# Product order of the last unit in the gate/up Winograd schedule, and the place of its second-half up sum on the vector engine

A Trainium2 kernel in raw Bass, reviewed for correctness before it was run.

## The reference

~~~python
import math
import jax, jax.numpy as jnp
from jax import lax
import numpy as np
D_MODEL = 1024
BATCH = 1
SEQ = 512
DEPTH = 1
HEAD_DIM = 64
MOBA_HEADS = D_MODEL // (2 * HEAD_DIM)
DIFF_HEADS = D_MODEL // (4 * HEAD_DIM)
MOBA_WIDTH = MOBA_HEADS * HEAD_DIM
DIFF_QK_WIDTH = DIFF_HEADS * 2 * HEAD_DIM
DIFF_V_DIM = 2 * HEAD_DIM
DIFF_WIDTH = DIFF_HEADS * DIFF_V_DIM
MIX_WIDTH = MOBA_WIDTH + DIFF_WIDTH
IN_PROJ_WIDTH = 3 * MOBA_WIDTH + 2 * DIFF_QK_WIDTH + DIFF_WIDTH
MOBA_BLOCK = 256
MOBA_TOPK = 3
MOBA_QCHUNK = 32
DENSE_QBLOCK = 128
FFN_HIDDEN = ((8 * D_MODEL + 3 * 256 - 1) // (3 * 256)) * 256
ROPE_THETA = 10000.0
RMS_EPS = 1e-6
kernel_name = "hymba_moba_diffattn_swiglu"
def rms_norm(x, gain):
    xf = x.astype(jnp.float32)
    xf = xf * lax.rsqrt(jnp.mean(xf * xf, axis=-1, keepdims=True) + RMS_EPS)
    return (xf * gain.astype(jnp.float32)).astype(x.dtype)
def rope_tables(seq, dim):
    inv = 1.0 / (ROPE_THETA ** (jnp.arange(0, dim, 2, dtype=jnp.float32) / dim))
    ang = jnp.arange(seq, dtype=jnp.float32)[:, None] * inv[None, :]
    ang = jnp.concatenate([ang, ang], axis=-1)
    return jnp.cos(ang), jnp.sin(ang)
def apply_rope(x, cos, sin):
    half = x.shape[-1] // 2
    rot = jnp.concatenate([-x[..., half:], x[..., :half]], axis=-1)
    return (x.astype(jnp.float32) * cos + rot.astype(jnp.float32) * sin).astype(x.dtype)
def moba_attention(q, k, v):
    B, H, S, D = q.shape
    s_pad = -(-S // MOBA_BLOCK) * MOBA_BLOCK
    pad = ((0, 0), (0, 0), (0, s_pad - S), (0, 0))
    q, k, v = jnp.pad(q, pad), jnp.pad(k, pad), jnp.pad(v, pad)
    nb = s_pad // MOBA_BLOCK
    top_k = min(MOBA_TOPK, nb)
    scale = D ** -0.5
    kb = k.reshape(B, H, nb, MOBA_BLOCK, D)
    vb = v.reshape(B, H, nb, MOBA_BLOCK, D)
    k_mean = jnp.mean(kb.astype(jnp.float32), axis=3).astype(k.dtype)
    b_ix = jnp.arange(B)[:, None, None, None]
    h_ix = jnp.arange(H)[None, :, None, None]
    C = MOBA_QCHUNK
    def chunk(c):
        start = c * C
        blk = start // MOBA_BLOCK
        qc = lax.dynamic_slice_in_dim(q, start, C, axis=2)
        gate = jnp.einsum('bhqd,bhnd->bhqn', qc, k_mean).astype(jnp.float32)
        gate = jnp.where(jnp.arange(nb) < blk, gate, -jnp.inf)
        _, sel = lax.top_k(gate, top_k)
        sel_valid = jnp.arange(top_k) < blk
        k_sel = kb[b_ix, h_ix, sel]
        v_sel = vb[b_ix, h_ix, sel]
        s_sel = jnp.einsum('bhqd,bhqrkd->bhqrk', qc, k_sel).astype(jnp.float32) * scale
        s_sel = jnp.where(sel_valid[:, None], s_sel, -jnp.inf)
        s_sel = s_sel.reshape(B, H, C, top_k * MOBA_BLOCK)
        k_own = lax.dynamic_index_in_dim(kb, blk, axis=2, keepdims=False)
        v_own = lax.dynamic_index_in_dim(vb, blk, axis=2, keepdims=False)
        s_own = jnp.einsum('bhqd,bhkd->bhqk', qc, k_own).astype(jnp.float32) * scale
        q_pos = start + jnp.arange(C)
        k_pos = blk * MOBA_BLOCK + jnp.arange(MOBA_BLOCK)
        s_own = jnp.where(k_pos[None, :] <= q_pos[:, None], s_own, -jnp.inf)
        p = jax.nn.softmax(jnp.concatenate([s_sel, s_own], axis=-1), axis=-1)
        p_sel = p[..., :top_k * MOBA_BLOCK].reshape(B, H, C, top_k, MOBA_BLOCK).astype(v.dtype)
        p_own = p[..., top_k * MOBA_BLOCK:].astype(v.dtype)
        return (jnp.einsum('bhqrk,bhqrkd->bhqd', p_sel, v_sel)
                + jnp.einsum('bhqk,bhkd->bhqd', p_own, v_own))
    outs = lax.map(chunk, jnp.arange(s_pad // C))
    out = outs.transpose(1, 2, 0, 3, 4).reshape(B, H, s_pad, D)
    return out[:, :, :S]
def diff_attention(q, k, v, lam):
    B, H, _, S, D = q.shape
    scale = D ** -0.5
    QB = DENSE_QBLOCK
    k_pos = jnp.arange(S)
    def qblock(i):
        start = i * QB
        qb = lax.dynamic_slice_in_dim(q, start, QB, axis=3)
        s = jnp.einsum('bhmqd,bhmkd->bhmqk', qb, k).astype(jnp.float32) * scale
        mask = k_pos[None, :] <= (start + jnp.arange(QB))[:, None]
        p = jax.nn.softmax(jnp.where(mask, s, -jnp.inf), axis=-1)
        a = p[:, :, 0] - lam * p[:, :, 1]
        return jnp.einsum('bhqk,bhkd->bhqd', a.astype(v.dtype), v)
    outs = lax.map(qblock, jnp.arange(S // QB))
    return outs.transpose(1, 2, 0, 3, 4).reshape(B, H, S, v.shape[-1])
def setup_inputs(seed: int = 0) -> dict:
    key = jax.random.key(seed)
    ks = jax.random.split(key, 17)
    f32 = jnp.float32
    def nrm(k, shape, scale):
        return jax.random.normal(k, shape, f32) * scale
    def gain(k, shape):
        return 1.0 + 0.02 * jax.random.normal(k, shape, f32)
    L = DEPTH
    return {
        "x": jax.random.normal(ks[0], (BATCH, SEQ, D_MODEL), f32),
        "attn_norm": gain(ks[1], (L, D_MODEL)),
        "w_in": nrm(ks[2], (L, D_MODEL, IN_PROJ_WIDTH), D_MODEL ** -0.5),
        "moba_q_norm": gain(ks[3], (L, HEAD_DIM)),
        "moba_k_norm": gain(ks[4], (L, HEAD_DIM)),
        "diff_q_norm": gain(ks[5], (L, HEAD_DIM)),
        "diff_k_norm": gain(ks[6], (L, HEAD_DIM)),
        "lambda_q1": nrm(ks[7], (L, HEAD_DIM), 0.1),
        "lambda_k1": nrm(ks[8], (L, HEAD_DIM), 0.1),
        "lambda_q2": nrm(ks[9], (L, HEAD_DIM), 0.1),
        "lambda_k2": nrm(ks[10], (L, HEAD_DIM), 0.1),
        "diff_subln": gain(ks[11], (L, DIFF_V_DIM)),
        "w_out": nrm(ks[12], (L, MIX_WIDTH, D_MODEL), MIX_WIDTH ** -0.5),
        "ffn_norm": gain(ks[13], (L, D_MODEL)),
        "w_gate": nrm(ks[14], (L, D_MODEL, FFN_HIDDEN), D_MODEL ** -0.5),
        "w_up": nrm(ks[15], (L, D_MODEL, FFN_HIDDEN), D_MODEL ** -0.5),
        "w_down": nrm(ks[16], (L, FFN_HIDDEN, D_MODEL), FFN_HIDDEN ** -0.5),
    }
def reference(x, attn_norm, w_in, moba_q_norm, moba_k_norm, diff_q_norm, diff_k_norm,
              lambda_q1, lambda_k1, lambda_q2, lambda_k2, diff_subln, w_out,
              ffn_norm, w_gate, w_up, w_down):
    B, S, _ = x.shape
    cos, sin = rope_tables(S, HEAD_DIM)
    splits = [MOBA_WIDTH, 2 * MOBA_WIDTH, 3 * MOBA_WIDTH,
              3 * MOBA_WIDTH + DIFF_QK_WIDTH, 3 * MOBA_WIDTH + 2 * DIFF_QK_WIDTH]
    for l in range(DEPTH):
        lambda_init = 0.8 - 0.6 * math.exp(-0.3 * l)
        h = rms_norm(x, attn_norm[l])
        proj = jnp.einsum('bsd,de->bse', h, w_in[l])
        mq, mk, mv, dq, dk, dv = jnp.split(proj, splits, axis=-1)
        mq = rms_norm(mq.reshape(B, S, MOBA_HEADS, HEAD_DIM), moba_q_norm[l]).transpose(0, 2, 1, 3)
        mk = rms_norm(mk.reshape(B, S, MOBA_HEADS, HEAD_DIM), moba_k_norm[l]).transpose(0, 2, 1, 3)
        mv = mv.reshape(B, S, MOBA_HEADS, HEAD_DIM).transpose(0, 2, 1, 3)
        mq, mk = apply_rope(mq, cos, sin), apply_rope(mk, cos, sin)
        moba_out = moba_attention(mq, mk, mv)
        moba_out = moba_out.transpose(0, 2, 1, 3).reshape(B, S, MOBA_WIDTH)
        dq = rms_norm(dq.reshape(B, S, DIFF_HEADS, 2, HEAD_DIM), diff_q_norm[l]).transpose(0, 2, 3, 1, 4)
        dk = rms_norm(dk.reshape(B, S, DIFF_HEADS, 2, HEAD_DIM), diff_k_norm[l]).transpose(0, 2, 3, 1, 4)
        dv = dv.reshape(B, S, DIFF_HEADS, DIFF_V_DIM).transpose(0, 2, 1, 3)
        dq, dk = apply_rope(dq, cos, sin), apply_rope(dk, cos, sin)
        lam = (jnp.exp(jnp.sum(lambda_q1[l].astype(jnp.float32) * lambda_k1[l].astype(jnp.float32)))
               - jnp.exp(jnp.sum(lambda_q2[l].astype(jnp.float32) * lambda_k2[l].astype(jnp.float32)))
               + lambda_init)
        diff_out = diff_attention(dq, dk, dv, lam)
        diff_out = rms_norm(diff_out, diff_subln[l]) * (1.0 - lambda_init)
        diff_out = diff_out.transpose(0, 2, 1, 3).reshape(B, S, DIFF_WIDTH)
        mixed = jnp.concatenate([moba_out, diff_out], axis=-1)
        x = x + jnp.einsum('bse,ed->bsd', mixed, w_out[l])
        h = rms_norm(x, ffn_norm[l])
        g = jnp.einsum('bsd,df->bsf', h, w_gate[l])
        u = jnp.einsum('bsd,df->bsf', h, w_up[l])
        x = x + jnp.einsum('bsf,fd->bsd', jax.nn.silu(g) * u, w_down[l])
    return x
_drawn_inputs = setup_inputs
def setup_inputs(seed=0):
    import zlib
    import numpy as np
    out = dict(_drawn_inputs(seed))
    spreads = {}
    factors = {'attn_norm': 2.757,
     'moba_q_norm': 8.0,
     'moba_k_norm': 8.0,
     'diff_q_norm': 4.857,
     'diff_k_norm': 4.754,
     'lambda_k1': 2.926,
     'lambda_q2': 7.528,
     'lambda_k2': 8.0,
     'diff_subln': 4.741,
     'ffn_norm': 4.152}
    for name, (base, spread) in spreads.items():
        noise = np.random.default_rng([zlib.crc32(name.encode()), seed]).standard_normal(out[name].shape)
        drawn = base * np.exp(spread * noise) if base else spread * noise
        out[name] = __import__('jax').numpy.asarray(drawn.astype(out[name].dtype))
    for name, factor in factors.items():
        out[name] = (out[name] * factor).astype(out[name].dtype)
    return out
~~~

## The kernel before

This version passed the check below.

Parts that the change does not touch are left out, as marked.

~~~python
from contextlib import ExitStack
import concourse.bass as bass
from concourse import mybir
ALU = mybir.AluOpType
ACT = mybir.ActivationFunctionType
AX = mybir.AxisListType
F32 = mybir.dt.float32
F32R = mybir.dt.float32r
U32 = mybir.dt.uint32
P = 128
SEQ = 512
D = 1024
FFN = 2816
HEAD = 64
EPS = 1e-6
BLOCK = 256
TT = SEQ // P
KT = D // P
PAIRS = 8
MOBA_PAIRS = 4
FT = FFN // P
LAMBDA_INIT = 0.8 - 0.6 * 1.0
Q_GAIN, K_GAIN = KT, KT + PAIRS
RSQRT_OPS = 9
CUBIC = 3.0 / 8.0
RSQRT_MAGIC = 0x5F3759DF
MASKED = -(2.0 ** 127)
MS_ROWS = 97
WARM = 9
IDLE = 2
VISITS = ((0, 1), (2,), (3,))
NV = len(VISITS)
FIRST_HALF, SECOND_HALF = slice(0, D // 2), slice(D // 2, D)
def score_at(qt):
    return 2 * P if qt == 0 else 0
OUT_BANKS = ((0, 1, 7, 2), (4, 5, 6, 3))
G_OUT = 3 * PAIRS
G_FFN = G_OUT + KT
G_DOWN = G_FFN + 2 * FT
TILES = G_DOWN + FT
UNITS = FT // 2
HALF = SEQ // 2
KTH = KT // 2
SLOTS = 4
assert FT % 2 == 0
assert SEQ // BLOCK == 2, "MoBA is causal attention for two blocks only"
RING3 = G_OUT + 3
LOADS_BEFORE = (RING3 // 3 + 1, RING3 // 3 + 1, RING3 // 3 + 1, 2)
assert RING3 % 4 == 3
def gate_order():
    order = [(role, 0) for role in ROLES]
    for u in range(1, UNITS):
        order += [("Q1", u)] + [("Q4", u - 1)] * (u > 1) + [("Q2", u)] + [("Q3", u - 1)] * (u > 1)
        order += [("Q6", u), ("Q5", u), ("Q7", u)]
    return order + [("Q4", UNITS - 1), ("Q3", UNITS - 1)]
ROLES = ("B11", "B21", "B12", "B22")
ORDER = gate_order()
PLACE = {q: n for n, q in enumerate(ORDER)}
PRODUCTS = len(ORDER)
AGAIN = SLOTS
FIRST = ((4, 0, 0), (4, 1, 1), (5, 0, 2), (5, 1, 3), (2, 0, 0), (2, 1, 1), (3, 0, 2), (3, 1, 3))
SUM_ORDER = [(u, n) for u in range(1, UNITS) for n in (1, 2, 3, 4)]
SUM_AT = {s: n + 1 for n, s in enumerate(SUM_ORDER)}
def done(n):
    return n + AGAIN + 1
DOWN = ("P1", "P2", "P5", "P6", "P3", "P7", "P4")
CHUNKS = (UNITS + 1) // 2
STEPS = len(DOWN) * CHUNKS
HOMES = {("B11", c): c for c in range(CHUNKS)} | {("B21", c): 6 + c for c in range(CHUNKS)} | {
    ("B22", c): (12, 13, 6, 7, 8, 9)[c] for c in range(CHUNKS)}
SUM_HALF = UNITS // 2 + 1
def step_at(q, c):
    return DOWN.index(q) * CHUNKS + c
def chunk_pairs(c):
    return min(2, UNITS - 2 * c)
def tenant(home, role):
    return 1 + (role == "B22" and home in (6, 7, 8, 9))
def build(nc, x, wt, vec, gain2, lams, ident_in, mask_in, cos_in, sin_in, out):
    with ExitStack() as ctx:
        cursor = [16512]
        def place(name, shape, dt, at=None):
            n = 4
            for s in shape[1:]:
                n *= s
            if at is None:
                at = cursor[0]
                cursor[0] += n
            return nc.alloc_sbuf_tensor_at(name, shape, dt, offset=at), at
        def sem(name):
            return ctx.enter_context(nc.semaphore(name))
        X, _ = place("residual", [P, TT, D], F32)
        RAW, _ = place("w_raw", [P, 4, D], F32)
        WH, at_wh = place("w_hi", [P, 4, D], F32R)
        WL, at_wl = place("w_lo", [P, 4, D], F32R)
        ident, _ = place("ident", [P, P], F32)
        mask, _ = place("mask", [P, P], F32)
        cosT, at_cos = place("cos", [P, SEQ], F32)
        sinT, _ = place("sin", [P, SEQ], F32)
        small, _ = place("small", [P, 256], F32)
        QG, at_tmp = place("q_gained", [P, SEQ], F32)
        QR, _ = place("q_rotated", [P, SEQ], F32)
        QS, _ = place("q_roped", [P, SEQ], F32)
        KG, _ = place("k_gained", [P, SEQ], F32)
        KR, _ = place("k_rotated", [P, SEQ], F32)
        KS, _ = place("k_roped", [P, SEQ], F32)
        VT, _ = place("v_by_dim", [P, SEQ], F32)
        C1, _ = place("q1_kept", [P, SEQ], F32, at_tmp)
        V3, _ = place("q167_kept", [P, SEQ], F32, at_tmp + 2048)
        V2A, _ = place("q16_kept_0", [P, SEQ], F32, at_tmp + 2 * 2048)
        G0, _ = place("gate_first", [P, SEQ], F32, at_tmp + 3 * 2048)
        T1, _ = place("w_sum_1", [P, D], F32, at_tmp + 4 * 2048)
        U1, _ = place("up_second", [P, SEQ], F32, at_tmp + 6 * 2048)
        WO, _ = place("w_out_parts", [P, 2, D], F32R, at_tmp)
        KB = 1024
        SHIFT = 320
        H1, r0 = place("h_parts", [P, KT, 2, SEQ], F32R)
        MIX, r1 = place("mixed_parts", [P, KT, 2, SEQ], F32R)
        SC, _ = place("h2_sum_parts", [P, 5, 2, KTH, HALF], F32R, r0 + SHIFT)
        LATE = [place(f"down_raw_{n}", [P, D], F32, r0 + (4 * n if n < 5 else 34) * KB)[0] for n in range(6)]
        SN, _ = place("hidden_sums", [P, UNITS, HALF], F32, r0 + 22 * KB)
        RAW1, _ = place("w_raw_odd", [P, 4, D], F32, r0 + 40 * KB + SHIFT)
        G1, _ = place("gate_second", [P, SEQ], F32, r0 + 56 * KB + SHIFT)
        U0, _ = place("up_first", [P, SEQ], F32, r0 + 58 * KB + SHIFT)
        V2B, _ = place("q16_kept_1", [P, SEQ], F32, r0 + 60 * KB + SHIFT)
        HID, _ = place("hidden", [P, FT, SEQ], F32, r0 + 62 * KB + SHIFT)
        A1, _ = place("h2_first_parts", [P, 2, KT, HALF], F32R, r0 + 106 * KB + SHIFT)
        AR, _ = place("hidden_parts", [P, SLOTS, 2, SEQ], F32R, r0 + 106 * KB + 512)
        T2, _ = place("w_sum_2", [P, D], F32, at_cos)
        V2 = (V2A, V2B)
        r2 = r1 + 32 * KB
        VF, _ = place("v_turned", [P, TT, P], F32, r2)
        QF, _ = place("q_ready", [P, SEQ], F32, r2 + 8 * KB)
        KF, _ = place("k_ready", [P, SEQ], F32, r2 + 10 * KB)
        SQQ, _ = place("q_squared", [P, SEQ], F32, r2 + 16 * KB)
        SQK, _ = place("k_squared", [P, SEQ], F32, r2 + 18 * KB)
        MSR, _ = place("mean_square_rows", [P, 2, HALF], F32, r2 + 2 * KB)
        KBC, _ = place("k_rstd_spread", [P, TT, 2, HEAD], F32, r2 + 20 * KB)
        ON, _ = place("o_normed", [P, TT, P], F32, r2 + 22 * KB)
        LAM0, _ = place("lambda_in", [P, 4 * HEAD], F32, r2 + 22 * KB)
        HN2, _ = place("h2_normed", [P, TT, D], F32, r2)
        JUNK2, _ = place("squares2", [P, D], F32, r2 + 16 * KB)
        G2, _ = place("ffn_gain", [P, D], F32, r2 + 20 * KB)
        r3 = r2 + 24 * KB
        H2R, _ = place("h2_by_dim", [P, KT, SEQ], F32, r3)
        SR, _ = place("h2_sums", [P, 4, KTH, HALF], F32, r2 + 2 * KB + SHIFT)
        PT, _ = place("probsT", [P, 2, TT, SEQ], F32, r3)
        JUNK, _ = place("squares", [P, 2, D], F32, r3 + 16 * KB)
        PR0, _ = place("probs_0", [P, 2, SEQ], F32, at_wh + 3 * 4 * D)
        PR1, _ = place("probs_1", [P, 2, SEQ], F32, at_wl + 3 * 4 * D)
        PR = (PR0, PR1)
        VEC = small[:, 0:28]
        IND = small[:, 26:28]
        NA = small[:, 32:48]
        NY = small[:, 64:80]
        NZ = small[:, 80:96]
        RQ = small[:, 96:104]
        SUM = small[:, 104:112]
        RS = small[:, 112:120]
        MX = small[:, 120:128]
        NB = small[:, 128:136]
        SS = small[:, 136:140]
        SO = small[:, 140:144]
        LP = small[:, 144:148]
        MLAM = small[:, 148:149]
        SUBG = small[:, 149:150]
        NL = small[:, 152:156]
        S2 = small[:, 156:160]
        EX = small[:, 160:176]
        EO = small[:, 176:180]
        XR = small[:, 180:184]
        ps = ctx.enter_context(nc.psum_tensor("ps", [P, 8, SEQ], F32))
        x_in = [sem(f"x_in{t}") for t in range(TT)]
        ident_in_s = sem("ident_in")
        small_in = sem("small_in")
        half_in = [sem(f"w_half_in{j}") for j in range(2)]
        half_hi, half_lo = sem("w_half_hi_ready"), sem("w_half_lo_ready")
        zero_s = sem("zeros_ready")
        rope_in = sem("rope_in")
        misc_in = sem("misc_in")
        gain2_in = sem("gain2_in")
        raw_in = [sem(f"raw_in{s}") for s in range(4)]
        raw1_in = [sem(f"raw_odd_in{s}") for s in range(4)]
        sums_w = sem("w_sums_ready")
        c_hi = sem("product_hi_ready")
        c_lo = sem("product_lo_ready")
        c_used = sem("product_done")
        h2r_s = sem("h2_evacuated")
        a1_hi, a1_lo = sem("h2_first_hi_ready"), sem("h2_first_lo_ready")
        a2_hi, a2_lo = sem("h2_second_hi_ready"), sem("h2_second_lo_ready")
        ring_used = sem("out_ring_used")
        sa_s, ss2_s, ss3_s, ss4_s = sem("h2_sum_a"), sem("h2_sum_2"), sem("h2_sum_3"), sem("h2_sum_4")
        sc_hi, sc_lo = sem("h2_sum_hi_ready"), sem("h2_sum_lo_ready")
        c1_s, v2_s, v3_s = sem("q1_kept"), sem("q16_kept"), sem("q167_kept")
        g0_s, u1_s, u0_s = sem("gate_first_sum"), sem("up_second_sum"), sem("up_first_sum")
        sg0_s, sg1_s = sem("silu_first"), sem("silu_second")
# ... lines 196 to 286 left out
        def down_raw_wait(engine, role, c):
            home = HOMES[role, c]
            odd = UNITS // 2
            before = 0 if home >= 8 else odd if home < 4 else LOADS_BEFORE[home % 4] + UNITS - odd
            engine.wait_ge(down_raw_sem(role, c), 16 * (before + tenant(home, role)))
        def down_rows(role, c):
# ... lines 293 to 311 left out
        def product_source(n):
            q, u = ORDER[n]
            if u == 0:
                return unit_raw(u, q)
            if q == "Q5":
                return T1[:]
            if q == "Q6":
                return T2[:]
            return unit_raw(u, {"Q1": "B11", "Q2": "B21", "Q7": "B12", "Q4": "B21", "Q3": "B22"}[q])
        def bank(q, u):
            if q in ("Q1", "Q6", "Q7", "Q4"):
                return (4, 6)[u % 2]
            return {"Q2": 5, "Q5": 7, "Q3": 7}[q]
        block = ctx.enter_context(nc.Block())
        @block.sync
        def _(sp):
# ... lines 328 to 364 left out
            def unit_load(u, role):
# ... lines 366 to 370 left out
                else:
                    last = {"B11": "Q1", "B21": "Q4", "B12": "Q7", "B22": "Q3"}[role] if u > 2 else role
                    sp.wait_ge(c_lo, PLACE[last, u - 2] + 1)
                    if role == "B11" and u > 2:
# ... lines 375 to 380 left out
            def down_load(role, c):
# ... lines 382 to 384 left out
                elif home < 8:
                    u = UNITS - 2 + home // 4
                    last = ("Q1", "Q4", "Q7", "Q3")[home % 4]
                    sp.wait_ge(c_lo, PLACE[last, u] + 1)
                    if home % 4 == 0:
# ... lines 390 to 392 left out
                sp.dma_start(down_raw(role, c).rearrange("p (f n) -> p f n", n=SEQ),
                             down_rows(role, c)).then_inc(down_raw_sem(role, c), 16)
            for u in range(UNITS):
                for role in ROLES:
                    unit_load(u, role)
# ... lines 398 to 426 left out
        def _(act):
# ... lines 428 to 446 left out
            def product_hi(n):
# ... lines 448 to 452 left out
                if u == 0:
                    unit_raw_wait(act, u, q)
                elif q in ("Q1", "Q2", "Q3"):
                    unit_raw_wait(act, u, {"Q1": "B11", "Q2": "B21", "Q3": "B22"}[q])
                else:
                    act.wait_ge(sums_w, SUM_AT[u, {"Q5": 1, "Q6": 2, "Q7": 3, "Q4": 4}[q]])
                nc.scalar.activation(WH[:, n % SLOTS], product_source(n), ACT.Copy).then_inc(c_hi, 1)
            def evacuate(p, j, bank, SQ, G, ev, col, evs, o_used):
# ... lines 461 to 484 left out
            def exps(t, v, moba):
                act.wait_ge(nb_s, t * NV + (v + 1))
                for qt in VISITS[v]:
                    W = (qt + 1) * P
# ... lines 489 to 652 left out
            def keep_q1(u):
                act.wait_ge(c_used, done(PLACE["Q1", u]))
                if u >= 2:
                    act.wait_ge(g0_s, u - 1)
                nc.scalar.activation(C1[:], ps[:, bank("Q1", u)], ACT.Copy).then_inc(c1_s, 1)
            def keep_q16(u):
                act.wait_ge(c_used, done(PLACE["Q6", u]))
                if u >= 3:
                    act.wait_ge(u0_s, u - 2)
                nc.scalar.activation(V2[u % 2][:], ps[:, bank("Q6", u)], ACT.Copy).then_inc(v2_s, 1)
            def keep_q167(u):
                act.wait_ge(c_used, done(PLACE["Q7", u]))
                if u >= 2:
                    act.wait_ge(u1_s, u - 1)
                nc.scalar.activation(V3[:], ps[:, bank("Q7", u)], ACT.Copy).then_inc(v3_s, 1)
            def silu_whole(n, G, sg):
                act.wait_ge(c_used, n)
# ... lines 670 to 673 left out
            def silu_second(u):
                act.wait_ge(c_used, done(PLACE["Q4", u]))
                act.wait_ge(hid_s, 2 * u if u == 1 else 2 * u - 1)
                nc.scalar.activation(G1[:], ps[:, bank("Q4", u)], ACT.Silu).then_inc(sg1_s, 1)
            def down_hi(s):
                n, q, c = PRODUCTS + s, DOWN[s // CHUNKS], s % CHUNKS
# ... lines 680 to 688 left out
            def hidden_hi(s):
                q, c = DOWN[s // CHUNKS], s % CHUNKS
                part = 1 if 2 * c + chunk_pairs(c) <= SUM_HALF else 2
                if s < SLOTS:
                    act.wait_ge(c_used, done(PLACE["Q2", UNITS - 1]))
                else:
                    act.wait_ge(c_used, done(PRODUCTS + s - SLOTS))
# ... lines 696 to 729 left out
            for n, (q, u) in enumerate(ORDER):
                if u == 0:
                    continue
                if q == "Q1":
                    keep_q1(u)
                if q == "Q6":
                    keep_q16(u)
                if q == "Q7":
                    keep_q167(u)
                if q == "Q4":
                    silu_second(u)
                if (q, u) == ("Q2", 1):
                    silu_first(1)
                if q == "Q3" and u + 1 < UNITS:
                    silu_first(u + 1)
                if n + SLOTS < PRODUCTS:
# ... lines 746 to 753 left out
        def _(dve):
# ... lines 755 to 866 left out
            def norm(t, v, moba):
# ... lines 868 to 877 left out
                for qt in VISITS[v]:
                    W = (qt + 1) * P
# ... lines 880 to 1066 left out
            def sum_2():
                nc.vector.tensor_tensor(SR[:, 2], H2R[:, 0:KTH, 0:HALF], H2R[:, 0:KTH, HALF:SEQ],
                                        ALU.subtract).then_inc(ss3_s, 1)
            def sum_3():
                dve.wait_ge(ss2_s, 2)
                nc.vector.tensor_tensor(SR[:, 3], H2R[:, KTH:KT, 0:HALF], SR[:, 1], ALU.add).then_inc(ss4_s, 1)
            def w_sum(u, n):
                b11, b21, b12, b22 = (unit_raw(u, role) for role in ROLES)
                if n == 1:
                    if u >= 2:
                        dve.wait_ge(c_lo, PLACE["Q5", u - 1] + 1)
                    unit_raw_wait(dve, u, "B11")
                    unit_raw_wait(dve, u, "B12")
                    nc.vector.tensor_tensor(T1[:], b11, b12, ALU.add).then_inc(sums_w, 1)
                if n == 2:
                    if u >= 2:
                        dve.wait_ge(c_lo, PLACE["Q6", u - 1] + 1)
                    unit_raw_wait(dve, u, "B22")
                    dve.wait_ge(sums_w, SUM_AT[u, 1])
                    nc.vector.tensor_tensor(T2[:], T1[:], b22, ALU.add).then_inc(sums_w, 1)
                if n == 3:
                    dve.wait_ge(sums_w, SUM_AT[u, 2])
                    nc.vector.tensor_tensor(b12, b22, b12, ALU.add).then_inc(sums_w, 1)
                if n == 4:
                    unit_raw_wait(dve, u, "B21")
                    dve.wait_ge(c_lo, PLACE["Q2", u] + 1)
                    dve.wait_ge(sums_w, SUM_AT[u, 3])
                    nc.vector.tensor_tensor(b21, T2[:], b21, ALU.add).then_inc(sums_w, 1)
            def sum_lo(i, source):
                dve.wait_ge(sc_hi, i + 1)
                nc.vector.tensor_tensor(SC[:, i, 1], source, SC[:, i, 0].bitcast(F32), ALU.subtract).then_inc(sc_lo, 1)
            def gate_first(u):
                dve.wait_ge(c1_s, u)
                dve.wait_ge(c_used, done(PLACE["Q2", u]))
                dve.wait_ge(hid_s, 2 * u)
                nc.vector.tensor_tensor(G0[:], ps[:, bank("Q2", u)], C1[:], ALU.add).then_inc(g0_s, 1)
            def up_second(u):
                dve.wait_ge(v3_s, u)
                dve.wait_ge(c_used, done(PLACE["Q5", u]))
                if u >= 2:
                    dve.wait_ge(hid_s, 2 * u - 1)
                nc.vector.tensor_tensor(U1[:], ps[:, bank("Q5", u)], V3[:], ALU.subtract).then_inc(u1_s, 1)
            def hidden_second(u):
                dve.wait_ge(sg1_s, u + 1)
                dve.wait_ge(u1_s, u)
                nc.vector.tensor_tensor(HID[:, 2 * u:2 * u + 2, HALF:SEQ], G1[:].rearrange("p (f q) -> p f q", f=2),
                                        U1[:].rearrange("p (f q) -> p f q", f=2), ALU.mult).then_inc(hid_s, 1)
            def up_and_hidden_first(u):
                dve.wait_ge(v2_s, u)
                dve.wait_ge(c_used, done(PLACE["Q3", u]))
                nc.vector.tensor_tensor(U0[:], ps[:, bank("Q3", u)], V2[u % 2][:], ALU.subtract).then_inc(u0_s, 1)
                dve.wait_ge(sg0_s, u + 1)
                dve.wait_ge(u0_s, u)
                nc.vector.tensor_tensor(HID[:, 2 * u:2 * u + 2, 0:HALF], G0[:].rearrange("p (f q) -> p f q", f=2),
                                        U0[:].rearrange("p (f q) -> p f q", f=2), ALU.mult).then_inc(hid_s, 1)
            def hidden_whole(n, G, sg, qs):
                dve.wait_ge(sg, 1)
                dve.wait_ge(c_used, n)
                nc.vector.tensor_tensor(HID[:, 0:2, qs], G[:].rearrange("p (f q) -> p f q", f=2),
                                        ps[:, FIRST[n - 1][0]].rearrange("p (f q) -> p f q", f=2),
                                        ALU.mult).then_inc(hid_s, 1)
            def down_lo(s):
                n, q, c = PRODUCTS + s, DOWN[s // CHUNKS], s % CHUNKS
                cs = slice(0, chunk_pairs(c) * SEQ)
                dve.wait_ge(c_hi, n + 1)
                nc.vector.tensor_tensor(WL[:, n % SLOTS, cs], down_source(q, c), WH[:, n % SLOTS, cs].bitcast(F32),
                                        ALU.subtract).then_inc(c_lo, 1)
            def hidden_lo(s):
                dve.wait_ge(ah_s, s + 1)
                nc.vector.tensor_tensor(hidden_part(s, 1), hidden_source(DOWN[s // CHUNKS], s % CHUNKS),
                                        hidden_part(s, 0).bitcast(F32), ALU.subtract).then_inc(al_s, 1)
            def part_pairs(part):
                return (0, SUM_HALF) if part == 1 else (SUM_HALF, UNITS - SUM_HALF)
            def hidden_sum_1(part):
                first, count = part_pairs(part)
                dve.wait_ge(c_used, done(PRODUCTS - 1))
                dve.wait_ge(hid_s, 2 * (first + count))
                nc.vector.tensor_tensor(SN[:, first:first + count], hidden_block(0, 1, first, count),
                                        hidden_block(1, 1, first, count), ALU.subtract).then_inc(s1_s, 1)
            def hidden_sum_3(part):
                first, count = part_pairs(part)
                dve.wait_ge(s1_s, part)
                nc.vector.tensor_tensor(hidden_block(0, 1, first, count), hidden_block(0, 0, first, count),
                                        hidden_block(0, 1, first, count), ALU.subtract).then_inc(s3_s, 1)
            def hidden_sum_2(part):
                first, count = part_pairs(part)
                dve.wait_ge(al_s, step_at("P5", (first + count - 1) // 2) + 1)
                nc.vector.tensor_tensor(SN[:, first:first + count], SN[:, first:first + count],
                                        hidden_block(0, 0, first, count), ALU.subtract).then_inc(s2_s_, 1)
            def hidden_sum_4(part):
                first, count = part_pairs(part)
                dve.wait_ge(al_s, step_at("P6", (first + count - 1) // 2) + 1)
                nc.vector.tensor_tensor(SN[:, first:first + count], SN[:, first:first + count],
                                        hidden_block(1, 0, first, count), ALU.add).then_inc(s4_s, 1)
            def fold(q, tokens, half, banks, op, added):
                dve.wait_ge(c_used, done(PRODUCTS + step_at(q, CHUNKS - 1)))
                at = (slice(None), slice(2 * tokens, 2 * tokens + 2), slice(half * SEQ, (half + 1) * SEQ))
                if op == ALU.add:
                    nc.vector.tensor_tensor(X[at], X[at], ps[:, banks:banks + 2], ALU.add).then_inc(added, 1)
                else:
                    nc.vector.tensor_tensor(X[at], X[at], ps[:, banks:banks + 2], ALU.subtract).then_inc(added, 1)
            product_lo(0)
            product_lo(1)
            for tt in range(TT):
                add_residual(0, tt)
            product_lo(2)
            product_lo(3)
            dve.wait_ge(gain2_in, 16)
            for tt in range(TT):
                add_residual(1, tt)
                if tt == 2:
                    first_lo(0)
                dve.wait_ge(s2_s, tt + 1)
                y = rsqrt(S2[:, tt:tt + 1], 1, 1.0 / D, h2_newton, tt)
                if tt == 2:
                    first_lo(1)
                nc.vector.scalar_tensor_tensor(out=HN2[:, tt], in0=X[:, tt], scalar=y, in1=G2[:], op0=ALU.mult,
                                               op1=ALU.mult).then_inc(hn, 1)
            sums(2)
            second_lo(2)
            sums(3)
            second_lo(3)
            sum_lo(0, SR[:, 1])
            sum_2()
            sum_lo(1, SR[:, 0])
            sum_3()
            w_sum(1, 1)
            hidden_whole(4, G0, sg0_s, slice(0, HALF))
            w_sum(1, 2)
            product_lo(4)
            sum_lo(2, SR[:, 2])
            w_sum(1, 3)
            product_lo(5)
            product_lo(6)
            sum_lo(3, SR[:, 3])
            product_lo(7)
            hidden_whole(8, G1, sg1_s, slice(HALF, SEQ))
            for n, (q, u) in enumerate(ORDER):
                if u == 0:
                    continue
                if q == "Q7":
                    up_second(u)
                if q == "Q4":
                    hidden_second(u)
                if q == "Q3":
                    up_and_hidden_first(u)
                    if u + 1 < UNITS:
                        gate_first(u + 1)
                if (q, u) == ("Q2", 1):
                    gate_first(1)
                if n + SLOTS < PRODUCTS:
                    product_lo(n + SLOTS)
                else:
                    down_lo(n + SLOTS - PRODUCTS)
                    hidden_lo(n + SLOTS - PRODUCTS)
                if q == "Q1" and u >= 2:
                    w_sum(u, 3)
                if q == "Q2":
                    w_sum(u, 4)
                if u < UNITS - 1 and q in ("Q6", "Q5"):
                    w_sum(u + 1, {"Q6": 1, "Q5": 2}[q])
            for s in range(SLOTS, STEPS):
                down_lo(s)
                hidden_lo(s)
                if s == step_at("P2", 2):
                    hidden_sum_1(1)
                if s == step_at("P2", 3):
                    fold("P1", 0, 0, 0, ALU.add, x11a_s)
                if s == step_at("P2", 4):
                    hidden_sum_1(2)
                if s == step_at("P2", 5):
                    hidden_sum_3(1)
                if s == step_at("P5", 1):
                    hidden_sum_3(2)
                if s == step_at("P5", 2):
                    hidden_sum_2(1)
                if s == step_at("P5", 3):
                    dve.wait_ge(x11a_s, 1)
                    fold("P2", 0, 0, 2, ALU.add, y_add)
                if s == step_at("P5", 5):
                    hidden_sum_2(2)
                if s == step_at("P6", 2):
                    hidden_sum_4(1)
                if s == step_at("P6", 3):
                    fold("P5", 1, 1, 4, ALU.add, x22a_s)
                if s == step_at("P6", 5):
                    hidden_sum_4(2)
                if s == step_at("P3", 3):
                    fold("P6", 0, 1, 0, ALU.subtract, x12a_s)
                if s == step_at("P7", 3):
                    dve.wait_ge(x12a_s, 1)
                    fold("P3", 0, 1, 4, ALU.add, y_add)
                if s == step_at("P4", 3):
                    dve.wait_ge(x22a_s, 1)
                    fold("P7", 1, 1, 0, ALU.subtract, y_add)
                    fold("P7", 1, 0, 0, ALU.add, x21a_s)
            dve.wait_ge(x21a_s, 1)
            for t in range(2):
                dve.wait_ge(y_done, t + 1)
                at = (slice(None), 2 + t, slice(0, SEQ))
                nc.vector.tensor_tensor(X[at], ps[:, 6 + t], X[at], ALU.add).then_inc(y_add, 1)
        @block.tensor
        def _(pe):
            def product(dst, lh, ll, rh, rl, start, stop):
                nc.tensor.matmul(dst, lh, rh, start=start, stop=False, skip_group_check=True)
                nc.tensor.matmul(dst, lh, rl, start=False, stop=False, skip_group_check=True)
                return nc.tensor.matmul(dst, ll, rh, start=False, stop=stop, skip_group_check=True)
            def project(p, n):
                j, k = divmod(n, KT)
                early = not from_(p, 1) and j < 2
                if early and k == 0:
                    pe.wait_ge(half_hi, j + 1)
                    pe.wait_ge(half_lo, j + 1)
                if k == (KTH if early else 0):
                    pe.wait_ge(w_hi, p * 3 + (j + 1))
                    pe.wait_ge(w_lo, p * 3 + (j + 1))
                if k == 0:
                    if j == 0 and from_(p, 1):
                        pe.wait_ge(v_ev, p)
                    if j == 1 and from_(p, 1):
                        pe.wait_ge(k_ev, p * 2)
                    if j == 2:
                        pe.wait_ge(q_ev, p * 2 + 2)
                if j == 0 and not from_(p, 1):
                    pe.wait_ge(hh, k + 1)
                    pe.wait_ge(hl, k + 1)
                w = slice(k * P, (k + 1) * P)
                ins = product(ps[:, j % 2], WH[:, j, w], WL[:, j, w], H1[:, k, 0], H1[:, k, 1], k == 0, k == KT - 1)
                if k == KT - 1:
                    ins.then_inc(w_used, 1)
            def squares_ready(p):
                pe.wait_ge(k_ev, p * 2 + 1)
                if from_(p, 1):
                    pe.wait_ge(vf_s, p)
                if from_(p, 2):
                    pe.wait_ge(ml_s, p - 1)
            def mean_square_rows(p):
                for half in range(2):
                    for n, SQ in enumerate((SQQ, SQK)):
                        at = 32 * (2 * n + half)
                        for a in range(2):
                            rows = slice(a * HEAD, (a + 1) * HEAD)
                            ins = nc.tensor.matmul(ps[at:at + 1, 6 + a, 0:HALF], IND[rows, a:a + 1],
                                                   SQ[rows, half * HALF:(half + 1) * HALF], start=True, stop=True,
                                                   skip_group_check=True)
                ins.then_inc(msr_s, 1)
            def mean_squares(p):
                pe.wait_ge(msr_ev, p + 1)
                for n in range(TT):
                    ins = nc.tensor.transpose(ps[:, 7, n * P:n * P + MS_ROWS],
                                              MSR[0:MS_ROWS, n // 2, n % 2 * P:(n % 2 + 1) * P],
                                              ident[0:MS_ROWS, 0:MS_ROWS])
                ins.then_inc(ms_s, 1)
            def spread_k(p):
                pe.wait_ge(kbc_s, p * 2 + 2)
                for tt in range(TT):
                    ins = nc.tensor.transpose(ps[:, 7, tt * P:(tt + 1) * P],
                                              KBC[:, tt].rearrange("p a e -> p (a e)"), ident[:])
                ins.then_inc(kb_s, 1)
            def turn_v(t):
                pe.wait_ge(v_ev, t + 1)
                pe.wait_ge(kn_s, t + 1)
                for tt in range(TT):
                    ins = nc.tensor.transpose(ps[:, 7, tt * P:(tt + 1) * P], VT[:, tt * P:(tt + 1) * P], ident[:])
                ins.then_inc(v_turn, 1)
            def scores(t, v):
                first = VISITS[v][0]
                if v == 0:
                    pe.wait_ge(q_step, t * 3 + 3)
                    pe.wait_ge(kn_s, t + 1)
                if from_(t, 1) or v >= 1:
                    pe.wait_ge(ex_s, t * 8 + 2 * first)
                rows = (slice(0, HEAD), slice(HEAD, P))
                for qt in VISITS[v]:
                    W = (qt + 1) * P
                    at = score_at(qt)
                    for a in range(2):
                        ins = nc.tensor.matmul(ps[:, 2 + a, at:at + W], QF[rows[a], qt * P:W], KF[rows[a], 0:W],
                                               start=True, stop=True, skip_group_check=True)
                ins.then_inc(sc_s, 1)
            def turn_p(t, qt, moba, squares_of=None):
# ... lines 1348 to 1610 left out
            def gate_product(n):
                q, u = ORDER[n]
                if u == 1 and q in ("Q6", "Q5", "Q7", "Q3"):
                    pe.wait_ge(sc_lo, {"Q6": 1, "Q5": 2, "Q7": 3, "Q3": 4}[q])
                if q == "Q1":
                    if u == 1:
                        pe.wait_ge(res, TT + 3)
                    else:
                        pe.wait_ge(sg1_s, u - 1)
                if q == "Q2":
                    if u == 1:
                        pe.wait_ge(hid_s, 1)
                    else:
                        pe.wait_ge(g0_s, u - 1)
                if q == "Q6":
                    pe.wait_ge(c1_s, u)
                if q == "Q7":
                    pe.wait_ge(v2_s, u)
                if q == "Q4":
                    pe.wait_ge(v3_s, u)
                if q == "Q5" and u >= 2:
                    pe.wait_ge(u0_s, u - 1)
                if q == "Q3":
                    pe.wait_ge(u1_s, u)
                pe.wait_ge(c_lo, n + 1)
                for f in range(2):
                    for k in range(KTH):
                        w = slice((f * KTH + k) * P, (f * KTH + k + 1) * P)
                        if q in ("Q1", "Q2"):
                            kk = k + KTH * (q == "Q2")
                            rh, rl = A1[:, 0, kk], A1[:, 1, kk]
                        else:
                            i = ("Q6", "Q5", "Q7", "Q3", "Q4").index(q)
                            rh, rl = SC[:, i, 0, k], SC[:, i, 1, k]
                        ins = product(ps[:, bank(q, u), f * HALF:(f + 1) * HALF], WH[:, n % SLOTS, w],
                                      WL[:, n % SLOTS, w], rh, rl,
                                      q in ("Q1", "Q2", "Q5") and f == 0 and k == 0, k == KTH - 1)
                ins.then_inc(c_used, 1)
            def down(s, pair, t):
# ... lines 1650 to 1663 left out
            TAIL = 2
            for s in range(STEPS - TAIL):
                down_ready(s)
                if s == step_at("P5", 0):
                    pe.wait_ge(sg1_s, UNITS)
                    pe.wait_ge(u0_s, UNITS - 1)
                if s == step_at("P6", 0):
                    pe.wait_ge(x11a_s, 1)
# ... lines 1672 to 1686 left out
def kernel(**inputs):
# ... lines 1688 to 1709 left out
    for p in range(PAIRS):
        kind = "moba" if p < MOBA_PAIRS else "diff"
        vec[:, 8 + p] = _np.tile(a[kind + "_q_norm"][0], 2)
        vec[:, 16 + p] = _np.tile(a[kind + "_k_norm"][0], 2)
# ... lines 1714 to 1717 left out
    cos = _np.tile(_np.cos(ang), (4, 1)).astype(f32)
    sin = _np.tile(_np.concatenate([-_np.sin(ang), _np.sin(ang)]), (2, 1)).astype(f32)
# ... lines 1720 to 1734 left out
    args = [nc.dram_tensor(n, v.shape, _mybir.dt.from_np(v.dtype), kind="ExternalInput").ap() for n, v in arrays.items()]
    out = nc.dram_tensor("out", (TT, P, D), _mybir.dt.float32, kind="ExternalOutput").ap()
# ... lines 1737 to 1740 left out
~~~

## The change

The gate and up projections run as seven Winograd products per unit, with two products of each unit issued during the next unit. For the last unit the change issues Q6 before the previous unit's Q3, and Q7 before Q5. ACT then gets time to copy Q1+Q6 and Q1+Q6+Q7 out of PSUM while the PE works in another bank, so the last Q4 waits less. `up_second` needs both Q7 and Q5, so on the last unit it moves to the Q5 position.

~~~diff
--- before.py
+++ after.py
@@ -38,8 +38,9 @@
 G_FFN = G_OUT + KT
 G_DOWN = G_FFN + 2 * FT
 TILES = G_DOWN + FT
 UNITS = FT // 2
+LAST = UNITS - 1
 HALF = SEQ // 2
 KTH = KT // 2
 SLOTS = 4
 assert FT % 2 == 0
@@ -48,12 +49,13 @@
 LOADS_BEFORE = (RING3 // 3 + 1, RING3 // 3 + 1, RING3 // 3 + 1, 2)
 assert RING3 % 4 == 3
 def gate_order():
     order = [(role, 0) for role in ROLES]
-    for u in range(1, UNITS):
+    for u in range(1, LAST):
         order += [("Q1", u)] + [("Q4", u - 1)] * (u > 1) + [("Q2", u)] + [("Q3", u - 1)] * (u > 1)
         order += [("Q6", u), ("Q5", u), ("Q7", u)]
-    return order + [("Q4", UNITS - 1), ("Q3", UNITS - 1)]
+    order += [("Q1", LAST), ("Q4", LAST - 1), ("Q2", LAST), ("Q6", LAST), ("Q3", LAST - 1), ("Q7", LAST)]
+    return order + [("Q5", LAST), ("Q4", LAST), ("Q3", LAST)]
 ROLES = ("B11", "B21", "B12", "B22")
 ORDER = gate_order()
 PLACE = {q: n for n, q in enumerate(ORDER)}
 PRODUCTS = len(ORDER)
@@ -1203,9 +1205,9 @@
             hidden_whole(8, G1, sg1_s, slice(HALF, SEQ))
             for n, (q, u) in enumerate(ORDER):
                 if u == 0:
                     continue
-                if q == "Q7":
+                if q == ("Q5" if u == LAST else "Q7"):
                     up_second(u)
                 if q == "Q4":
                     hidden_second(u)
                 if q == "Q3":
~~~

## The check

The check is the build for the chip, then a run in the instruction-level simulator with its race detector on. The run must end, and the outputs must be finite and agree with the reference within bounds. The ways it can end:

A. it passes
B. a data race: two accesses to the same memory (SBUF, PSUM or DRAM) that nothing orders, a PSUM bank conflict among them
C. a semaphore race: a wait that different increments can meet, or an increment or clear that is not ordered with a wait and can change what the wait sees
D. deadlock or hang: instructions wait on each other for ever, whether the build finds the cycle, the simulator stops, or the run times out
E. NaN or inf turns up in an output or on the way
F. wrong values: finite, but they differ from the reference by more than the check allows
G. a read of memory that was never written or still holds another tile's data, or an access out of bounds
H. the build refuses the kernel: no space, an operand or instruction that the hardware rules do not allow, or a check of the builder such as low-precision accumulation
I. the chip stops the program with an error

## The review, before the run

Write b for `PLACE["Q1", 10]`. Then b = 4 + 5 + 8·7 = 65 and PRODUCTS stays 74. The new tail is b Q1(10), b+1 Q4(9), b+2 Q2(10), b+3 Q6(10), b+4 Q3(9), b+5 Q7(10), b+6 Q5(10), b+7 Q4(10), b+8 Q3(10). Every (q, u) appears once. `LAST` and `ROLES` exist before `gate_order()` is called.

**PSUM bank 7.** Q5 starts the bank and Q3 adds to it. By the Trainium skill's PSUM page, a starting matmul clears the accumulate bits of its bank, not the data; Q5(10) then overwrites the columns that hold Q3(9)'s sums, so Q5(10) must not come before Q3(9) has been evacuated. Q3(9) is at b+4 and Q5(10) at b+6. Q5 also waits `u0_s >= u - 1` = 9, which `up_and_hidden_first(9)` raises. Q3(10) waits `u1_s >= 10`, raised after `up_second(10)` has read the bank. Safe.

**PSUM bank 4.** The sequence is Q1, keep, Q6, keep, Q7, keep, Q4, guarded by `c1_s`, `v2_s` and `v3_s` ≥ 10. Q1(10) waits `sg1_s >= 9`, which is unit 8's last read. Unit 9 uses bank 6. Bank 5 is unchanged.

**V2.** `keep_q16(10)` now runs before `up_and_hidden_first(9)` reads its copy. The copies alternate: unit 10 writes V2A and unit 9 reads V2B. V2A's last reader is covered by `act.wait_ge(u0_s, u - 2)` = 8. Safe.

**C1, V3, U1, G0, G1.**
- `keep_q167(10)` waits `u1_s >= 9`.
- `up_second(10)` waits `hid_s >= 19`, raised by `hidden_second(9)` at b+1.
- `gate_first(10)` waits `hid_s >= 20`, raised by `hidden_first(9)` just before it on DVE.
- Q4(9), Q3(9), Q4(10), Q3(10) keep their relative order, so `hid_s` counts keep their meaning.

**Weight sums.** Lookahead is four items.
- Q6(10) is prepared at item b-1 and needs `w_sum(10, 2)`, issued at Q5(9) = b-2.
- Q7(10) is prepared at b+1 and needs `w_sum(10, 3)`, issued at b.
- Q5(10) is prepared at b+2 from T1, which nothing overwrites because there is no unit 11.
- Q4(10) is prepared at b+3 and needs `w_sum(10, 4)`, issued at b+2.

Each sum precedes its use in DVE program order, so ACT's wait on `sums_w` cannot block DVE in a cycle.

**Deadlock trace.**
- At b+3 ACT needs Q6(10), whose low part was issued at b-1.
- At b+4 DVE waits for Q3(9) (`c_lo` b+5, issued at b). ACT waits in `silu_first(10)` for `gate_first(10)`, which follows on DVE.
- At b+5 ACT keeps Q7(10).
- At b+6 `up_second(10)` finds `v3_s` = 10 and waits for Q5(10), whose only late condition, `u0_s` = 9, was met at b+4.
- At b+7 and b+8 the chain is as before.

Leaving `up_second` at Q7 would have made DVE wait early for Q5. The moved test avoids that.

**Loads over dead weights.** Waits go through `PLACE`, so they follow the order. Home 3 waits for Q3(9) at `c_lo` b+5 and home 6 for Q7(10) at b+6. B12's readers, `w_sum` 1 and 3 and then Q7, all come earlier.

**A1 under AR.** `hidden_hi` waits for Q2(10), still the last reader of A1. SN's first write waits `done(PRODUCTS - 1)`.

**Least trusted.** The `LATE` buffers lie over SC, and the wait for homes 8 to 13 is left out. SC's Q5 part spans 8 KB+320 to 16 KB+320 from r0. It touches homes 10, 11 and the first 320 bytes of home 12. A single wait for Q7(10) would once have covered Q5 and no longer would. A wait for the end of the products, for Q4(10), or for any index from b+6 on stays safe, since b+3 to b+6 hold the same set of products as before. A per-home wait naming Q5 for homes 10 and 11 also stays safe if home 12 is issued after them on the in-order SP queue.

Numerics do not change: sums inside each bank keep their order (Q1, Q6, Q7, Q4 and Q5, Q3). Shapes and dtypes are untouched.

Chances: A 0.86, B 0.07, C 0.01, D 0.03, E 0.005, F 0.015, G 0.005, H 0.003, I 0.002.

Forecast: A.

## The result

The version passed the check. It also gave the right result on a Trainium2 chip.

## An earlier try

An earlier version of this change deadlocked:

~~~text
DeadlockException: Deadlock detected!
simulate(): machine quiescent with 7 timeline(s) still parked — deadlock:
  core 0 I-1289: parked on SemWait { wait: SyncWait { sync_type: semaphore, id: 122, ant_name: Some("w_sums_ready"), wait_mode: sem_ge_imm, wait_value: Some(38), wait_reg: None }, receive_overhead_ns: 8 }
  core 0 I-1291: parked on DeviceAcquire { device: Engine { engine: Activation, component: WAIT_STAGE }, role: OTHER, parts: DeviceParts { mask: 65535, mode: 0 } }
  core 0 I-2899: parked on SemWait { wait: SyncWait { sync_type: semaphore, id: 123, ant_name: Some("product_hi_ready"), wait_mode: sem_ge_imm, wait_value: Some(68), wait_reg: None }, receive_overhead_ns: 7 }
  core 0 I-2902: parked on DeviceAcquire { device: Engine { engine: DVE, component: WAIT_STAGE }, role: OTHER, parts: DeviceParts { mask: 65535, mode: 0 } }
  core 0 I-308: parked on SemWait { wait: SyncWait { sync_type: semaphore, id: 124, ant_name: Some("product_lo_ready"), wait_mode: sem_ge_imm, wait_value: Some(69), wait_reg: None }, receive_overhead_ns: 0 }
[cut]
~~~

From that version to this one:

~~~diff
--- before.py
+++ after.py
@@ -47,21 +47,20 @@
 assert SEQ // BLOCK == 2, "MoBA is causal attention for two blocks only"
 RING3 = G_OUT + 3
 LOADS_BEFORE = (RING3 // 3 + 1, RING3 // 3 + 1, RING3 // 3 + 1, 2)
 assert RING3 % 4 == 3
 def gate_order():
     order = [(role, 0) for role in ROLES]
     for u in range(1, LAST):
         order += [("Q1", u)] + [("Q4", u - 1)] * (u > 1) + [("Q2", u)] + [("Q3", u - 1)] * (u > 1)
         order += [("Q6", u), ("Q5", u), ("Q7", u)]
-    u = LAST
-    order += [("Q1", u), ("Q4", u - 1), ("Q6", u), ("Q3", u - 1), ("Q7", u), ("Q2", u), ("Q5", u)]
-    return order + [("Q4", u), ("Q3", u)]
+    order += [("Q1", LAST), ("Q4", LAST - 1), ("Q2", LAST), ("Q6", LAST), ("Q3", LAST - 1), ("Q7", LAST)]
+    return order + [("Q5", LAST), ("Q4", LAST), ("Q3", LAST)]
 ROLES = ("B11", "B21", "B12", "B22")
 ORDER = gate_order()
 PLACE = {q: n for n, q in enumerate(ORDER)}
 PRODUCTS = len(ORDER)
 AGAIN = SLOTS
 FIRST = ((4, 0, 0), (4, 1, 1), (5, 0, 2), (5, 1, 3), (2, 0, 0), (2, 1, 1), (3, 0, 2), (3, 1, 3))
 SUM_ORDER = [(u, n) for u in range(1, UNITS) for n in (1, 2, 3, 4)]
 SUM_AT = {s: n + 1 for n, s in enumerate(SUM_ORDER)}
 def done(n):
@@ -735,21 +734,21 @@
                     continue
                 if q == "Q1":
                     keep_q1(u)
                 if q == "Q6":
                     keep_q16(u)
                 if q == "Q7":
                     keep_q167(u)
                 if q == "Q4":
                     silu_second(u)
-                if q == "Q2" and u in (1, LAST):
-                    silu_first(u)
-                if q == "Q3" and u + 1 < LAST:
+                if (q, u) == ("Q2", 1):
+                    silu_first(1)
+                if q == "Q3" and u + 1 < UNITS:
                     silu_first(u + 1)
                 if n + SLOTS < PRODUCTS:
                     product_hi(n + SLOTS)
                 else:
                     down_hi(n + SLOTS - PRODUCTS)
                     hidden_hi(n + SLOTS - PRODUCTS)
             for s in range(SLOTS, STEPS):
                 down_hi(s)
                 hidden_hi(s)
@@ -1201,38 +1200,36 @@
             w_sum(1, 3)
             product_lo(5)
             product_lo(6)
             sum_lo(3, SR[:, 3])
             product_lo(7)
             hidden_whole(8, G1, sg1_s, slice(HALF, SEQ))
             for n, (q, u) in enumerate(ORDER):
                 if u == 0:
                     continue
-                if (q == "Q7" and u < LAST) or (q == "Q5" and u == LAST):
+                if q == ("Q5" if u == LAST else "Q7"):
                     up_second(u)
                 if q == "Q4":
                     hidden_second(u)
                 if q == "Q3":
                     up_and_hidden_first(u)
-                    if u + 1 < LAST:
+                    if u + 1 < UNITS:
                         gate_first(u + 1)
-                if q == "Q2" and u in (1, LAST):
-                    gate_first(u)
+                if (q, u) == ("Q2", 1):
+                    gate_first(1)
                 if n + SLOTS < PRODUCTS:
                     product_lo(n + SLOTS)
                 else:
                     down_lo(n + SLOTS - PRODUCTS)
                     hidden_lo(n + SLOTS - PRODUCTS)
-                if q == "Q1" and 2 <= u < LAST:
+                if q == "Q1" and u >= 2:
                     w_sum(u, 3)
-                if q == "Q7" and u + 1 == LAST:
-                    w_sum(LAST, 3)
-                if (q == "Q2" and u < LAST) or (q == "Q6" and u == LAST):
+                if q == "Q2":
                     w_sum(u, 4)
                 if u < UNITS - 1 and q in ("Q6", "Q5"):
                     w_sum(u + 1, {"Q6": 1, "Q5": 2}[q])
             for s in range(SLOTS, STEPS):
                 down_lo(s)
                 hidden_lo(s)
                 if s == step_at("P2", 2):
                     hidden_sum_1(1)
                 if s == step_at("P2", 3):
~~~

## Which parts matter

Each of these was run through the same check:

- the change without its part at lines 52 to 55 (from `for u in range(1, UNITS):`) of the kernel before: passed the check
- the change without its part at lines 1207 to 1207 (from `if q == "Q7":`) of the kernel before: passed the check

## Why

Let b stand for `PLACE["Q1", 10]`, which is 65. The loops on ACT and DVE run ahead by `SLOTS` = 4: trip n prepares product n + 4. For the new order not to deadlock on `sums_w`, each weight sum must stand, in DVE code order, before the preparation that reads it.

**Weight sum for Q6(10), and the earlier try.** The counts are `SUM_AT[10, 2]` = 38 and `SUM_AT[10, 3]` = 39.

- In the earlier try Q6(10) was product b+2 = 67, prepared in trip 63, which is Q5(9). In that DVE trip `product_lo(n + SLOTS)` stands first and `w_sum(u + 1, {"Q6": 1, "Q5": 2}[q])` last.
- ACT waits on `sums_w` ≥ 38 inside `product_hi(67)`, before the activation that raises `c_hi` to 68. DVE waits on `c_hi` ≥ 68 inside `product_lo(67)`, before the sum that would raise `sums_w` to 38. Each waits for what the other issues later.
- The dump shows both values: `w_sums_ready` at 38 next to a parked Activation stage, and `product_hi_ready` at 68 next to a parked DVE stage. The wait on `product_lo_ready` at 69 fits the load for home 3, which waits for Q3(9), then product 68. It is a follower of the cycle, not a part of it.
- In this version Q6(10) is product 68, prepared in trip 64. `w_sum(10, 2)` still ends trip 63, one trip earlier in DVE order. The margin is a single trip.

**The other sums.**

- `w_sum(10, 3)` ends trip b, and Q7(10) is prepared in trip b+1.
- `w_sum(10, 4)` ends trip b+2, and Q4(10) is prepared in trip b+3.
- Moving Q7 or Q4 one place earlier, with the sums left where they are, would build the same cycle (not run).
- Q5(10) reads T1, made in trip b-3 and not overwritten later.

**Bank 7.** Q5(10) starts the bank that Q3(9) used. Q3(9) is product b+4 and Q5(10) is b+6. `pe.wait_ge(u0_s, u - 1)` holds Q5(10) until `up_and_hidden_first(9)` has read the bank. Q5(10) placed before Q3(9) would leave PE waiting for a read of a product it issues later (not run). Q3(10) waits for `u1_s` ≥ 10, raised by `up_second(10)`.

**Bank 4.** The waits on `c1_s`, `v2_s` and `v3_s` put each copy between Q1, Q6, Q7 and Q4. Q3(9) and Q5(10), both in bank 7, now fill the gaps after Q6 and Q7.

**The V2 copies.** `keep_q16(10)` now runs in trip b+3, before unit 9's copy is read in trip b+4. `V2[u % 2]` keeps them apart: unit 10 writes V2A and unit 9 reads V2B. One shared buffer with no stronger wait could be overwritten too early (not run).

**The first gate half.** `gate_first(10)` sits in the Q3(9) trip and needs Q2(10). Q2(10) is product b+2, before Q3(9). `hid_s` ≥ 20 is met by `up_and_hidden_first(9)` just above it.

**The place of `up_second`.** Both runs with one part left out passed, so each part passes the check without the other. With the new order and the old test, DVE waits in trip b+5 for Q5(10). Its low part was issued in trip b+2 and `u0_s` reached 9 in trip b+4, so PE can finish it. The move changes when DVE waits, not whether it can go on.

**Not settled.** No run shows a gain in time. The late-load waits are among the lines left out; only the passes speak for them. Whether the earlier try had faults behind its first deadlock is not known.

## On a chip

The version also gave the right result on a Trainium2 chip, so the result there is not open for the run made. The Trainium skill's PSUM page says that the hardware does not arbitrate two engines in one bank and quadrant, so the bank 4 and bank 7 waits matter there as well. Nothing shown tells whether the new order is faster on the chip.

## The review in hindsight

The forecast was right. The step that decided it was "Each sum precedes its use in DVE program order, so ACT's wait on `sums_w` cannot block DVE in a cycle." That is the property the earlier try lacked: there `w_sum(10, 2)` and `product_lo(67)` shared a trip, with the sum after the product.

Two places could have said more. The review listed the trips (b-1 against b-2 for Q6) but did not say that the margin is one trip, or that the order inside a DVE trip, `product_lo` before `w_sum`, makes an equal trip fatal. It gave a deadlock 0.03 and a race 0.07, although the nearest slip in this change is a deadlock.

It also wrote, under its deadlock trace, "Leaving `up_second` at Q7 would have made DVE wait early for Q5." The wait is real, but the run with that part left out passed. The review's own facts close it: Q5(10) is prepared in trip b+2 and `u0_s` reaches 9 in trip b+4, both before trip b+5.

## What to carry to other kernels

When products are reordered in loops that prepare work several trips ahead, find for each moved product the trip that prepares it and the trip that makes its input. Where one engine issues both, the input must come first in that engine's code order; in one trip, the order of the lines decides. Here the try that deadlocked had Q6(10) one place earlier in the order list than the version that passed, among other differences. An early wait need not be a cycle: check whether everything the awaited product needs, through the waits of the other engines too, can be done without the waiting engine going on.
